# A change to a kernel

A Trainium2 kernel in raw Bass. Each change is traced through the code before it is run; then its result is given, and at the end why.

## The inputs

From the reference program:

~~~python
D_MODEL = 1024
BATCH = 1
SEQ = 256
DEPTH = 2
HEAD_DIM = 64
N_MIXERS = 4
N_HEADS = D_MODEL // (N_MIXERS * HEAD_DIM)
W_A = N_HEADS * HEAD_DIM
W_B = N_HEADS * HEAD_DIM
W_C = N_HEADS * HEAD_DIM
W_D = N_HEADS * HEAD_DIM
D_MIX = W_A + W_B + W_C + W_D
IN_COLS = 3 * W_A + 2 * W_B + 3 * W_C + 3 * W_D
MOBA_BLOCK = 256
MOBA_TOPK = 3
MOBA_Q_CHUNK = 32
SGU_CHUNK = 128
CONV_WIDTH = 3
DILATED_PATTERNS = ((128, 1), (512, 4), (2048, 16))
D_FF = 2816
N_EXPERTS = 8
TOP_K = 2
MOE_BLOCK = 256
N_DENSE = (DEPTH + 1) // 2
N_MOE = DEPTH // 2
RMS_EPS = 1e-6
LN_EPS = 1e-5
ATTN_SCALE = HEAD_DIM ** -0.5
kernel_name = 'hybrid_moba_sgu_conv_dilated_moe_block'
_drawn_inputs = setup_inputs
def setup_inputs(seed: int = 0) -> dict:
    key = jax.random.key(seed)
    ks = jax.random.split(key, 18)
    def nrm(k, shape, scale):
        return jax.random.normal(k, shape, jnp.float32) * scale
    return {
        'x': nrm(ks[0], (BATCH, SEQ, D_MODEL), 1.0),
        'g_mix': 1.0 + nrm(ks[1], (DEPTH, D_MODEL), 0.02),
        'w_in': nrm(ks[2], (DEPTH, D_MODEL, IN_COLS), D_MODEL ** -0.5),
        'sgu_ln_g': 1.0 + nrm(ks[3], (DEPTH, W_B), 0.02),
        'sgu_w': nrm(ks[4], (DEPTH, N_HEADS, SGU_CHUNK, SGU_CHUNK), SGU_CHUNK ** -0.5),
        'sgu_b': nrm(ks[5], (DEPTH, N_HEADS, SGU_CHUNK), 0.02),
        'conv_w': nrm(ks[6], (DEPTH, CONV_WIDTH, W_C), CONV_WIDTH ** -0.5),
        'w_out': nrm(ks[7], (DEPTH, D_MIX, D_MODEL), D_MIX ** -0.5),
        'g_ffn': 1.0 + nrm(ks[8], (DEPTH, D_MODEL), 0.02),
        'dense_w_gate': nrm(ks[9], (N_DENSE, D_MODEL, D_FF), D_MODEL ** -0.5),
        'dense_w_up': nrm(ks[10], (N_DENSE, D_MODEL, D_FF), D_MODEL ** -0.5),
        'dense_w_down': nrm(ks[11], (N_DENSE, D_FF, D_MODEL), D_FF ** -0.5),
        'router_w': nrm(ks[12], (N_MOE, D_MODEL, N_EXPERTS), D_MODEL ** -0.5),
        'moe_w_gate': nrm(ks[13], (N_MOE, N_EXPERTS, D_MODEL, D_FF), D_MODEL ** -0.5),
        'moe_w_up': nrm(ks[14], (N_MOE, N_EXPERTS, D_MODEL, D_FF), D_MODEL ** -0.5),
        'moe_w_down': nrm(ks[15], (N_MOE, N_EXPERTS, D_FF, D_MODEL), D_FF ** -0.5),
        'g_final': 1.0 + nrm(ks[16], (D_MODEL,), 0.02),
    }
def setup_inputs(seed=0):
    import zlib
    import numpy as np
    out = dict(_drawn_inputs(seed))
    spreads = {}
    factors = {'sgu_ln_g': 3.694, 'sgu_b': 3.52, 'g_final': 2.862}
    for name, (base, spread) in spreads.items():
        noise = np.random.default_rng([zlib.crc32(name.encode()), seed]).standard_normal(out[name].shape)
        drawn = base * np.exp(spread * noise) if base else spread * noise
        out[name] = __import__('jax').numpy.asarray(drawn.astype(out[name].dtype))
    for name, factor in factors.items():
        out[name] = (out[name] * factor).astype(out[name].dtype)
    return out
~~~

## The kernel

This version passes the check below. Parts that the changes do not touch are left out, as marked.

~~~python
from contextlib import ExitStack
import concourse.bass as bass
from concourse import mybir
P = 128
TOK = 256
T = TOK // P
D = 1024
KD = D // P
F = 2816
GC = F // 4
HC = GC // 2
UE = 4 * GC
NE = 8
H, DH = 4, 64
W = H * DH
RING = 3
FH = F // 2 // P
C_E, C_IOTA, C_MA, C_MD, C_U, C_ONE, C_CAUS, C_TIE = 0, 258, 386, 642, 898, 1026, 1154, 1282
C_ALL = C_TIE + 64
U_IN, U_OUT, U_DENSE, U_MOE = (0, 39), (11, 50), 15, 54
ORDER = (0, 1, 8, 9, 4, 3, 6, 7, 2, 10, 5)
DENSE = ([(w, 0, i) for i in range(4) for w in "gu"] + [("g", 1, 0), ("u", 1, 0), ("g", 1, 1), ("u", 1, 1),
         ("d", 0, 0), ("d", 0, 1), ("g", 1, 2), ("u", 1, 2), ("g", 1, 3), ("u", 1, 3), ("d", 0, 2), ("d", 0, 3)]
         + [("d", 1, i) for i in range(4)])
U_EXPERT = 24
FAR = 1000.0
T_USES = 8
PASS_USES = NE * T_USES
T_BANK = (4, 5) * 3 + (4, 5, 0, 1, 2, 3)
def flat_pieces(uu, quarters=11, total=4 * FH):
    q0, out = quarters * uu, []
    q, end = q0, min(q0 + quarters, total)
    while q < end:
        n = 2 if q % 2 == 0 and q + 1 < end else 1
        out.append(((q - q0) * 256, q // 4, (q % 4) // 2, (q % 2) * 256, 256 * n))
        q += n
    return out
def build(nc, x, g_mix, w_in, sgu_ln_g, sgu_w, sgu_b, conv_w, w_out, g_ffn, dense_w_gate, dense_w_up, dense_w_down,
          router_w, moe_w_gate, moe_w_up, moe_w_down, g_final, consts, out):
    f32, f32r, i32 = mybir.dt.float32, mybir.dt.float32r, mybir.dt.int32
    ALU, ACT, AX = mybir.AluOpType, mybir.ActivationFunctionType, mybir.AxisListType
    ctx = ExitStack()
    with ctx:
        def sb(name, shape, dt=f32, stack=ctx):
            return stack.enter_context(nc.sbuf_tensor(name, shape, dt))
        def sem(name):
            return ctx.enter_context(nc.semaphore(name))
        raw = sb("raw", [P, RING, UE])
        whi = sb("whi", [P, RING, UE], f32r)
        wlo = sb("wlo", [P, RING, UE], f32r)
        xs = sb("xs", [P, T, D])
        hThi = sb("hThi", [P, KD, TOK], f32r)
        hTlo = sb("hTlo", [P, KD, TOK], f32r)
# ... lines 54 to 88 left out
        sel = sb("sel", [P, T, P], f32r)
# ... lines 90 to 93 left out
        y_hi, y_lo = hThi[:, :, P:TOK], hTlo[:, :, P:TOK]
        aTf = z[:, 0, 0:KD * TOK].rearrange("p (k n) -> p k n", k=KD)
        ps = ctx.enter_context(nc.psum_tensor("ps", [P, 8, 512], f32))
# ... lines 97 to 99 left out
        raw_in = [sem(f"raw_in{i}") for i in range(RING + 1)]
        hi_ready, lo_ready = sem("hi_ready"), sem("lo_ready")
        unit_used = sem("unit_used")
        x_in = [sem("x_in0"), sem("x_in1")]
        e_in, cst_in, gain_in, wr_in = sem("e_in"), sem("cst_in"), sem("gain_in"), sem("wr_in")
        tri_ready = sem("tri_ready")
        mixc_in, sgw_in = sem("mixc_in"), sem("sgw_in")
# ... lines 107 to 120 left out
        h_split, hTf_ready, lg_filled, lg_ready = sem("h_split"), sem("hTf_ready"), sem("lg_filled"), sem("lg_ready")
# ... lines 122 to 125 left out
        t_filled = [sem("t_filled0"), sem("t_filled1")]
        t_freed = [sem("t_freed0"), sem("t_freed1")]
        a_hi = sem("a_hi")
        a_filled, a_freed = sem("a_filled"), sem("a_freed")
        g_filled, g_freed = sem("g_filled"), sem("g_freed")
        m_silu, m_mul, m_yhi, m_y = sem("m_silu"), sem("m_mul"), sem("m_yhi"), sem("m_y")
        c_filled, c_read = sem("c_filled"), sem("c_read")
# ... lines 133 to 137 left out
        def raw_slot(n):
            m = n - U_MOE
            s = m % (RING + 1) if m >= 0 else n % RING
            count = n // RING + 1 if m < 0 else m // (RING + 1) + 1 + (U_MOE // RING if s < RING else 0)
            return s, (raw[:, s, :] if s < RING else raw3[:]), count
        def tp_group(q, b):
            return (0, 2, 1, 3)[b] if q in (1, 4) else b
        def tp_bank(q, b):
            return (2 if q == 3 else 4) + tp_group(q, b)
        gather_bank = (2, 3, 0, 1)
        block = ctx.enter_context(nc.Block())
        x_t = x[0].rearrange("(t p) d -> p t d", p=P)
        out_t = out[0].rearrange("(t p) d -> p t d", p=P)
        def block_src(w, kh, g):
            return w.rearrange("(k p) n -> p k n", p=P)[:, 4 * kh:4 * kh + 4, g * GC:(g + 1) * GC]
        def blk(slot_ap):
            return slot_ap.rearrange("p (k n) -> p k n", k=4)
        @block.sync
        def _(sp):
            def load(n, src, off, block_unit=False):
                s, slot, _ = raw_slot(n)
                if n - U_MOE == RING:
                    sp.wait_ge(y_ready, 14)
                else:
                    sp.wait_ge(lo_ready, off + (n - (RING if n - U_MOE < RING else RING + 1) + 1))
                sp.dma_start(blk(slot) if block_unit else slot, src).then_inc(raw_in[s], 16)
            def gain_load(src, q):
                if q:
                    sp.wait_ge(xg_ready, 4 * q)
                sp.dma_start(gain[:], src.partition_broadcast(P)).then_inc(gain_in, 16)
            def column_load(n, w, rows, c0, width):
                v = w.rearrange("(k p) n -> p k n" if rows == KD else "(p k) n -> p k n", p=P)[:, :, c0:c0 + width]
                s = n % RING
                if n >= RING:
                    sp.wait_ge(lo_ready, n - RING + 1)
                dst = raw[:, s, 0:rows * width].rearrange("p (k n) -> p k n", k=rows)
                sp.dma_start(dst, v).then_inc(raw_in[s], 16)
            def mixer_constants(l):
                if l:
                    sp.wait_ge(y_ready, l * 7)
                sp.dma_start(convb[:], conv_w[l].partition_broadcast(P)).then_inc(mixc_in, 16)
                sp.dma_start(lngb[:], sgu_ln_g[l].partition_broadcast(P)).then_inc(mixc_in, 16)
                sp.dma_start(sgb[:], sgu_b[l].rearrange("g t -> t g"), allow_slow_non_contiguous=True).then_inc(mixc_in, 16)
            def mixer_sgu(l):
                sp.dma_start(sgw[:], sgu_w[l].rearrange("g t s -> t g s")).then_inc(sgw_in, 16)
            def w_in_loads(l, a, b):
                for i in range(a, b):
                    column_load(U_IN[l] + i, w_in[l], KD, ORDER[i] * W, W)
            def w_out_loads(l):
                for i in range(4):
                    column_load(U_OUT[l] + i, w_out[l], KD, i * 256, 256)
            sp.dma_start(cst[:, 0:C_IOTA], consts[:, 0:C_IOTA]).then_inc(e_in, 16)
            gain_load(g_mix[0], 0)
            for half in range(2):
                cols = slice(half * D // 2, (half + 1) * D // 2)
                sp.dma_start(xs[:, :, cols], x_t[:, :, cols]).then_inc(x_in[half], 16)
            w_in_loads(0, 0, 2)
            sp.dma_start(cst[:, C_IOTA:C_ALL], consts[:, C_IOTA:C_ALL]).then_inc(cst_in, 16)
            w_in_loads(0, 2, 3)
            mixer_sgu(0)
# ... lines 198 to 217 left out
            def one(e):
                return slice(e, e + 1) if isinstance(e, int) else bass.ds(e, 1)
# ... lines 220 to 242 left out
            sp.wait_ge(out_done, 16 * T)
        @block.scalar
        def _(act):
            def split(n, off=0, rounds=0):
                s, (rs, slot, count) = n % RING, raw_slot(n)
                act.wait_ge(raw_in[rs], 16 * count + rounds * 16)
                if n >= RING:
                    act.wait_ge(unit_used, off + (n - RING + 1))
                nc.scalar.activation(whi[:, s, :], slot, ACT.Copy).then_inc(hi_ready, 1)
            def split_w(n, width):
                s = n % RING
                act.wait_ge(raw_in[s], 16 * (n // RING + 1))
                if n >= RING:
                    act.wait_ge(unit_used, n - RING + 1)
                nc.scalar.activation(whi[:, s, 0:width], raw[:, s, 0:width], ACT.Copy).then_inc(hi_ready, 1)
            def hi_part(q, b):
                act.wait_ge(tp_filled, 4 * q + b + 1)
                g = tp_group(q, b)
                nc.scalar.activation(hThi[:, 2 * g:2 * g + 2, :],
                                     ps[:, tp_bank(q, b), :].rearrange("p (k n) -> p k n", k=2), ACT.Copy).then_inc(tp_hi, 1)
            def root_table():
                act.wait_ge(warm, 1)
                nc.scalar.activation(small[:, 31:32], small[:, 30:31], ACT.Sqrt).then_inc(act_step, 1)
            def squares(q, piece, cols):
                for t in range(T):
                    if q or piece or t:
                        act.wait_ge(ss_ready, 4 * q + 2 * piece + t)
                    c = 32 * piece + t
                    nc.scalar.activation(yb[:, cols], xs[:, t, cols], ACT.Square, accum_out=small[:, c:c + 1]).then_inc(ss_ready, 1)
            def root(q):
                act.wait_ge(v_ready, q + 1)
                nc.scalar.activation(small[:, 4:6], small[:, 2:4], ACT.Sqrt).then_inc(sd_ready, 1)
            def norm(q, tq, done, count, left, first=0, part=hi_part):
                root_table()
                act.wait_ge(done, count - 1)
                squares(q, 0, slice(0, 3 * D // 4))
                if left:
                    act.wait_ge(unit_used, left)
                for b in range(first, 3):
                    part(tq, b)
                act.wait_ge(done, count)
                squares(q, 1, slice(3 * D // 4, D))
                part(tq, 3)
                root(q)
            def aTf_part(q, b):
                act.wait_ge(tp_filled, 4 * q + b + 1)
                nc.scalar.activation(aTf[:, 2 * b:2 * b + 2, :],
                                     ps[:, tp_bank(q, b), :].rearrange("p (k n) -> p k n", k=2), ACT.Copy).then_inc(hTf_ready, 1)
# ... lines 291 to 359 left out
                            nc.scalar.activation(acts[half][:, t, g * HC:(g + 1) * HC], ps[:, t, 0:HC], ACT.Silu,
                                                 scale=small[:, 6 + t:7 + t]).then_inc(d_silu, 1)
            root_table()
            for b in range(4):
                hi_part(0, b)
            for n in range(2):
                split_w(n, KD * 256)
            squares(0, 0, slice(0, 3 * D // 4))
            squares(0, 1, slice(3 * D // 4, D))
            root(0)
# ... lines 370 to 384 left out
            def gather_copy(count, part):
                act.wait_ge(g_filled, count)
                dst = (hThi, hTlo)[part // 2][:, 4 * (part % 2):4 * (part % 2) + 4, 0:P]
                nc.scalar.activation(dst, ps[:, gather_bank[part], :].rearrange("p (k n) -> p k n", k=4),
                                     ACT.Copy).then_inc(g_freed, 1)
            def expert(base, off, rounds, uses, use_off, k, k0, last):
                use = uses
                for i in range(5, 29):
                    if i % 4 == 1 and i < 20:
                        g = (i - 5) // 4
                        act.wait_ge(unit_used, off + (base + 4 * g + 2))
                        nc.scalar.activation(
                            act_b[:, g * GC:(g + 1) * GC].rearrange("p (h n) -> p h n", h=2),
                            ps[:, 0:2, 0:HC], ACT.Silu).then_inc(m_silu, 1)
                    if not (last and i >= U_EXPERT):
                        split(base + i, off, rounds)
                    if i == 7:
                        for t in range(T):
                            b = use % 2
                            act.wait_ge(t_filled[b], use_off + (use // 2 + 1))
                            nc.scalar.activation(selT[:, t, :], ps[:, 6 + b, 0:P], ACT.Copy).then_inc(t_freed[b], 1)
                            use += 1
                    for j in {12: (0,), 13: (1,), 14: (2,), 19: (3,), 20: (4, 5)}.get(i, ()):
                        half, jj = divmod(j, 3)
                        m = min(4, FH - 4 * jj)
                        if j in (3, 4):
                            bank = j - 3
                            act.wait_ge(a_filled, k * 2 + (2 * k0 + j - 2))
                        else:
                            bank = 6 + use % 2
                            act.wait_ge(t_filled[use % 2], use_off + (use // 2 + 1))
                            use += 1
                        c0 = (half * FH + 4 * jj) * P
                        nc.scalar.activation(aThi[:, c0:c0 + m * P], ps[:, bank, 0:m * P], ACT.Copy).then_inc(a_hi, 1)
                    if not last and 22 <= i < 26:
                        gather_copy(k * 4 + (4 * k0 + i - 17), i - 22)
                    if i == 26:
                        act.wait_ge(unit_used, off + (base + U_EXPERT))
                        nc.scalar.activation(y_hi, ps[:, 4:6, :].rearrange("p b (k n) -> p (b k) n", n=P), ACT.Copy).then_inc(m_yhi, 1)
            def experts(p):
                base, uses = U_MOE + p * NE * U_EXPERT, p * PASS_USES
                if p:
                    for i in range(3):
                        split(base + i)
                for k in range(4):
                    gather_copy(4 * NE * p + k + 1, k)
                for i in range(3, 5):
                    split(base + i)
                with act.Fori(0, NE - 1) as e:
                    nc.scalar.activation(small[:, 31:32], small[:, 30:31], ACT.Silu).then_inc(act_step, 1)
                    expert(base, e * U_EXPERT, e * (U_EXPERT // (RING + 1)), uses, e * (T_USES // 2), e, NE * p, False)
                e = NE - 1
                expert(base + e * U_EXPERT, 0, 0, uses + e * T_USES, 0, e, NE * p, True)
# ... lines 438 to 454 left out
        def _(dve):
            steps = [0]
            def link(ins):
                steps[0] += 1
                ins.then_inc(dve_step, 1)
                dve.wait_ge(dve_step, steps[0])
            def split(n, off=0, width=UE):
                s, (_, slot, _) = n % RING, raw_slot(n)
                dve.wait_ge(hi_ready, off + (n + 1))
                nc.vector.tensor_tensor(wlo[:, s, 0:width], slot[:, 0:width], whi[:, s, 0:width].bitcast(f32),
                                        ALU.subtract).then_inc(lo_ready, 1)
            def inverse_root(v, sd, r, t1, step, done=None):
                step(nc.vector.reciprocal(r, sd))
                step(nc.vector.tensor_tensor(t1, r, r, ALU.mult))
                step(nc.vector.scalar_tensor_tensor(t1, t1, -0.5, v, ALU.mult, ALU.mult))
                last = nc.vector.scalar_tensor_tensor(r, t1, 1.5, r, ALU.add, ALU.mult)
                if done is None:
                    step(last)
                else:
                    last.then_inc(done, 1)
            def gained(q, xg, b):
                if b == 0:
                    dve.wait_ge(gain_in, 16 * (q + 1))
                if q == 0:
                    dve.wait_ge(x_in[b // 2], 16)
                sl = slice(b * 256, (b + 1) * 256)
                nc.vector.tensor_tensor(xg[:, :, sl], xs[:, :, sl], gain[:, sl].unsqueeze(1).to_broadcast([P, T, 256]),
                                        ALU.mult).then_inc(xg_ready, 1)
            def norm(q, tq):
                if tq is not None:
                    for b in range(4):
                        lo_part(tq, b)
                if q == 0:
                    for n in range(2):
                        split(n, width=KD * 256)
                dve.wait_ge(ss_ready, 4 * q + 4)
                link(nc.vector.tensor_tensor(small[:, 2:4], small[:, 0:2], small[:, 32:34], ALU.add))
                nc.vector.tensor_scalar(small[:, 2:4], small[:, 2:4], 1.0 / D, 1e-6, ALU.mult, ALU.add).then_inc(v_ready, 1)
                dve.wait_ge(sd_ready, q + 1)
                inverse_root(small[:, 2:4], small[:, 4:6], small[:, 6:8], small[:, 12:14], link, rs_ready)
            def lo_part(q, b):
                dve.wait_ge(tp_hi, 4 * q + b + 1)
                g = tp_group(q, b)
                nc.vector.tensor_tensor(hTlo[:, 2 * g:2 * g + 2, :],
                                        ps[:, tp_bank(q, b), :].rearrange("p (k n) -> p k n", k=2),
                                        hThi[:, 2 * g:2 * g + 2, :].bitcast(f32),
                                        ALU.subtract).then_inc(tp_lo, 1)
            def heads(ap):
                return ap.unsqueeze(2).to_broadcast([P, H, DH])
            def per_head(ap):
                return ap.rearrange("p (h c) -> p h c", h=H)
# ... lines 506 to 508 left out
                def tap(j):
                    return convb[:, j:j + 1, :].to_broadcast([P, T, W])
# ... lines 511 to 615 left out
                            dve.wait_ge(d_added, 4 + g + 1)
                            gained(2, ymix, g)
            nc.vector.memset(small[:, 30:31], 1.0).then_inc(warm, 1)
            for b in range(4):
                gained(0, ymix, b)
            norm(0, 0)
            split(2, width=KD * 256)
# ... lines 623 to 656 left out
            def select(e):
                for t in range(T):
                    nc.vector.tensor_scalar(sel[:, t, :], iota, slot[:, t, bass.ds(e, 1)], None,
                                            ALU.is_equal).then_inc(sel_ready, 1)
# ... lines 661 to 672 left out
            def a_lo(j, use, seen):
                half, jj = divmod(j, 3)
                m = min(4, FH - 4 * jj)
                bank, done = (j - 3, a_freed) if j in (3, 4) else (6 + use % 2, t_freed[use % 2])
                dve.wait_ge(a_hi, seen)
                c0 = (half * FH + 4 * jj) * P
                nc.vector.tensor_tensor(aTlo[:, c0:c0 + m * P], ps[:, bank, 0:m * P],
                                        aThi[:, c0:c0 + m * P].bitcast(f32), ALU.subtract).then_inc(done, 1)
            def combine_add(bank, part, e, done):
                t, half = divmod(part, 2)
                xpart = xs[:, t, half * 512:(half + 1) * 512]
                nc.vector.scalar_tensor_tensor(xpart, ps[:, bank, :], gate[:, t, bass.ds(e, 1)], xpart,
                                               ALU.mult, ALU.add).then_inc(done, 1)
            def expert(base, off, uses, use_off, e, k, k0, last):
                use = uses
                for i in range(5, 29):
                    if i in (6, 10, 14, 18):
                        g = (i - 6) // 4
                        dve.wait_ge(m_silu, k * 4 + (4 * k0 + g + 1))
                        dve.wait_ge(unit_used, off + (base + 4 * g + 4))
                        a = act_b[:, g * GC:(g + 1) * GC].rearrange("p (h n) -> p h n", h=2)
                        nc.vector.tensor_tensor(a, ps[:, 2:4, 0:HC], a, ALU.mult).then_inc(m_mul, 1)
                    if not (last and i >= U_EXPERT):
                        split(base + i, off)
                    if i == 5:
                        use += 2
                    for j in {12: (0,), 13: (1,), 14: (2,), 19: (3,), 20: (4, 5)}.get(i, ()):
                        a_lo(j, use, k * 6 + (6 * k0 + j + 1))
                        use += j not in (3, 4)
                    if i == 15 and not last:
                        select(e + 1)
                    if i == 26:
                        dve.wait_ge(m_yhi, k + (k0 + 1))
                        nc.vector.tensor_tensor(y_lo, ps[:, 4:6, :].rearrange("p b (k n) -> p (b k) n", n=P), y_hi.bitcast(f32),
                                                ALU.subtract).then_inc(m_y, 1)
                    if i == 27:
                        for part in range(2):
                            dve.wait_ge(t_filled[use % 2], use_off + (use // 2 + 1))
                            combine_add(6 + use % 2, part, e, t_freed[use % 2])
                            use += 1
                    if i == 28:
                        for part in (2, 3):
                            dve.wait_ge(c_filled, k * 2 + (2 * k0 + part - 1))
                            combine_add(2 + part, part, e, c_read)
            def experts(p):
                base, uses = U_MOE + p * NE * U_EXPERT, p * PASS_USES
                if p:
                    select(0)
                for i in range(0 if p else 2, 3):
                    split(base + i)
                for i in range(3, 5):
                    split(base + i)
                with dve.Fori(0, NE - 1) as e:
                    expert(base, e * U_EXPERT, uses, e * (T_USES // 2), e, e, NE * p, False)
                e = NE - 1
                expert(base + e * U_EXPERT, 0, uses + e * T_USES, 0, e, e, NE * p, True)
# ... lines 729 to 745 left out
            def flink(ins):
                last_step[0] += 1
                ins.then_inc(f_step, 1)
                dve.wait_ge(f_step, last_step[0])
# ... lines 750 to 759 left out
        def _(pe):
            def mm(out_ap, lhsT, rhs, start, stop):
                return nc.tensor.matmul(out_ap, lhsT, rhs, start=start, stop=stop)
            def keep_clock(n):
                for _ in range(n):
                    mm(ps[:, 3, 0:HC], whi[:, U_MOE % RING, 0:P], whi[:, U_MOE % RING, 0:HC], True, True)
            def block_unit(n, kh, banks, tiles, off=0):
                s = n % RING
                pe.wait_ge(lo_ready, off + (n + 1))
                for k in range(4):
                    kk = 4 * kh + k
                    first, lastk = kk == 0, kk == KD - 1
                    for t in range(tiles):
                        xh, xl = (h[:, kk, t * P:(t + 1) * P] for h in (hThi, hTlo))
                        for lhsT, w, st, en in ((xh, whi, first, False), (xh, wlo, False, False), (xl, whi, False, lastk)):
                            for h in range(2):
                                c0 = k * GC + h * HC
                                ins = mm(ps[:, banks[t] + h, 0:HC], lhsT, w[:, s, c0:c0 + HC], st, en)
                ins.then_inc(unit_used, 1)
            def flat_unit(n, pieces, hi, lo, banks, tiles, is_first, is_last, off=0):
                s = n % RING
                pe.wait_ge(lo_ready, off + (n + 1))
                for c in sorted({pc[1] for pc in pieces}):
                    row = [pc for pc in pieces if pc[1] == c]
                    for t in range(tiles):
                        for lhsT, w, part in ((hi(c, t), whi, 0), (hi(c, t), wlo, 1), (lo(c, t), whi, 2)):
                            for o, _, half, col, wd in row:
                                ins = mm(ps[:, banks[t] + half, col:col + wd], lhsT, w[:, s, o:o + wd],
                                         is_first(c) and part == 0, is_last(c) and part == 2)
                ins.then_inc(unit_used, 1)
# ... lines 790 to 800 left out
            def parts_of(q):
                def wait(t, j):
                    if t == 0 and j % 2 == 0:
                        pe.wait_ge(tp_lo, 4 * q + j // 2 + 1)
                return wait
            def x_hi(k, t):
                return hThi[:, k, t * P:(t + 1) * P]
            def x_lo(k, t):
                return hTlo[:, k, t * P:(t + 1) * P]
            def transposes(q, b, rows):
                for k in range(2):
                    for t in range(T):
                        c0 = (2 * tp_group(q, b) + k) * P
                        ins = nc.tensor.transpose(ps[:, tp_bank(q, b), (k * T + t) * P:(k * T + t + 1) * P],
                                                  rows[:, t, c0:c0 + P], ident)
                ins.then_inc(tp_filled, 1)
            def x_transposes(q, norm_q, b, rows):
                pe.wait_ge(xg_ready, 4 * norm_q + b + 1)
                transposes(q, b, rows)
            def route(b):
                pe.wait_ge(hTf_ready, b + 1)
                for t in range(T):
                    for k in (2 * b, 2 * b + 1):
                        ins = mm(ps[:, t, 0:NE], aTf[:, k, t * P:(t + 1) * P], wr[:, k, :], k == 0, k == KD - 1)
                return ins
            def mixer(l):
                def y_transposes(b):
                    pe.wait_ge(y_ready, 7 * l + (2, 3, 5, 7)[b])
                    transposes(3 * l + 1, b, ymix)
# ... lines 830 to 849 left out
                def spatial_columns():
                    pe.wait_ge(sgw_masked, l + 1)
                    for g in range(H):
                        ins = nc.tensor.transpose(ps[:, 2, g * P:(g + 1) * P], sgm[:, g, :], ident)
                    ins.then_inc(sgT_filled, 1)
# ... lines 855 to 987 left out
            def room(use, use_off):
                if use >= 2:
                    pe.wait_ge(t_freed[use % 2], use_off + use // 2)
            def read(use, use_off):
                pe.wait_ge(t_freed[use % 2], use_off + (use // 2 + 1))
            def gather(part):
                h = (hhi, hlo)[part // 2]
                for k in range(4):
                    for t in range(T):
                        ins = mm(ps[:, gather_bank[part], k * P:(k + 1) * P], h[:, t, (4 * (part % 2) + k) * P:(4 * (part % 2) + k + 1) * P], sel[:, t, :],
                                 t == 0, t == 1)
                ins.then_inc(g_filled, 1)
            def combine(bank, part, done):
                t, half = divmod(part, 2)
                for y, first in ((y_hi, True), (y_lo, False)):
                    ins = mm(ps[:, bank, :], selT[:, t, :], y[:, 4 * half:4 * half + 4, :], first, not first)
                ins.then_inc(done, 1)
            def a_columns(j, use, use_off):
                half, jj = divmod(j, 3)
                if j in (3, 4):
                    bank, done = j - 3, a_filled
                else:
                    bank, done = 6 + use % 2, t_filled[use % 2]
                    room(use, use_off)
                a = act_b[:, half * FH * P:(half + 1) * FH * P]
                for c in range(min(4, FH - 4 * jj)):
                    ins = nc.tensor.transpose(ps[:, bank, c * P:(c + 1) * P], a[:, 4 * jj + c::FH], ident)
                ins.then_inc(done, 1)
            def moe_unit(i, base, off, uses, use_off):
                n = base + i
                if i % U_EXPERT < 16:
                    j = i % U_EXPERT
                    b0 = (0, 2)[(j % 4) // 2]
                    block_unit(n, j % 2, (b0,), 1, off)
                else:
                    half, uu = divmod(i - 16, 4)
                    flat_unit(n, flat_pieces(uu), lambda c, t: aThi[:, (half * FH + c) * P:(half * FH + c + 1) * P],
                              lambda c, t: aTlo[:, (half * FH + c) * P:(half * FH + c + 1) * P], (4,), 1,
                              lambda c: half == 0 and c == 0, lambda c: half == 1 and c == FH - 1, off)
            def expert(base, off, uses, use_off, k, k0, last):
                use = uses
                for i in range(2, 24 if last else 26):
                    g = (i // 4) % 6
                    if i % 4 == 0 and (i < 16 or i == 24):
                        pe.wait_ge(m_silu, k * 4 + (4 * k0 + (g if i < 16 else 4)))
                    if i in (6, 10, 14):
                        pe.wait_ge(m_mul, k * 4 + (4 * k0 + g))
                    if i == 16:
                        for j in range(3):
                            read(uses + 2 + j, use_off)
                    if i == 20:
                        pe.wait_ge(a_freed, k * 2 + (2 * k0 + 2))
                        read(uses + 5, use_off)
                    if i == 24:
                        pe.wait_ge(g_freed, k * 4 + (4 * k0 + 8))
                    moe_unit(i, base, off, uses, use_off)
                    if i == 4:
                        for t in range(T):
                            room(use, use_off)
                            nc.tensor.transpose(ps[:, 6 + use % 2, 0:P], sel[:, t, :].bitcast(f32), ident).then_inc(t_filled[use % 2], 1)
                            use += 1
                    if i == 9:
                        pe.wait_ge(m_mul, k * 4 + (4 * k0 + 2))
                    if i == 16:
                        pe.wait_ge(m_mul, k * 4 + (4 * k0 + 4))
                    for j in {9: (0,), 10: (1,), 11: (2,), 16: (3,), 17: (4, 5)}.get(i, ()):
                        a_columns(j, use, use_off)
                        use += j not in (3, 4)
                    if not last and 19 <= i < 23:
                        if i == 19:
                            pe.wait_ge(sel_ready, k * 2 + (2 * k0 + 4))
                        if i == 21:
                            pe.wait_ge(a_freed, k * 2 + (2 * k0 + 2))
                        gather(i - 19)
                    if i == 25 or (last and i == 23):
                        pe.wait_ge(m_y, k + (k0 + 1))
                        for part in range(2):
                            room(use, use_off)
                            combine(6 + use % 2, part, t_filled[use % 2])
                            use += 1
                        for part in (2, 3):
                            combine(2 + part, part, c_filled)
            def experts(p):
                base, uses = U_MOE + p * NE * U_EXPERT, p * PASS_USES
                pe.wait_ge(sel_ready, 2 * NE * p + 2)
                for k in range(4):
                    if k == 2 and not p:
                        pe.wait_ge(h_split, 4)
                    gather(k)
                pe.wait_ge(g_freed, 4 * NE * p + 4)
                for i in range(2):
                    moe_unit(i, base, 0, 0, 0)
                with pe.Fori(0, NE - 1) as e:
                    expert(base, e * U_EXPERT, uses, e * (T_USES // 2), e, NE * p, False)
                e = NE - 1
                expert(base + e * U_EXPERT, 0, uses + e * T_USES, 0, e, NE * p, True)
# ... lines 1084 to 1088 left out
_INS = ['x', 'g_mix', 'w_in', 'sgu_ln_g', 'sgu_w', 'sgu_b', 'conv_w', 'w_out', 'g_ffn', 'dense_w_gate', 'dense_w_up',
        'dense_w_down', 'router_w', 'moe_w_gate', 'moe_w_up', 'moe_w_down', 'g_final']
_OUTS = [((1, 256, 1024), 'float32')]
# ... lines 1092 to 1108 left out
def kernel(**inputs):
# ... lines 1110 to 1115 left out
    for name, a in [(n, inputs[n]) for n in _INS] + [('consts', _constants(_np))]:
        a = _np.ascontiguousarray(a)
        arrays[f"in_{name}_dram"] = a
        args.append(nc.dram_tensor(f"in_{name}_dram", a.shape, _mybir.dt.from_np(a.dtype), kind="ExternalInput").ap())
    for i, (shape, dtype) in enumerate(_OUTS):
        dt = _mybir.dt.from_np(_np.dtype(dtype))
        args.append(nc.dram_tensor(f"out_{i}_dram", shape, dt, kind="ExternalOutput").ap())
# ... lines 1123 to 1126 left out
~~~

## The check

Each version is built for the chip and then run in the instruction-level simulator with its race detector on. The run must end, and the outputs must be finite and agree with the reference within bounds. A version can fail by a data race, a semaphore race, a deadlock, NaN or inf, wrong values, a read of memory that it has not written, or a refusal by the build. The simulator fills memory that was never written with NaN and refuses most reads of bytes that still belong to an earlier tile. The race detector takes semaphore waits and drains, with what follows from them, as order. Queue order serves between TensorE's matmuls and transposes, except in the row-tile case below; on another engine it does not order a compute instruction's write after an earlier compute instruction's read, whatever the distance. It also counts as data races, when nothing orders them, two engines on one PSUM bank and 32-partition quadrant, reads included; two matmuls from different row tiles of one tiling mode into one bank and quadrant; and two Pool instructions in which different Q7 cores both read or both write the same 16 partitions, the cores being counted from each operand's start partition. A wait on an engine's compute instruction covers its earlier compute instructions. Most reads of SBUF or PSUM bytes last written under another tensor's name are refused, padding included.

## Change 1, to the kernel above

~~~diff
--- before.py
+++ after.py
@@ -24,6 +24,7 @@
          + [("d", 1, i) for i in range(4)])
 U_EXPERT = 24
 FAR = 1000.0
+LAST_PART = 7 * 256
 T_USES = 8
 PASS_USES = NE * T_USES
 T_BANK = (4, 5) * 3 + (4, 5, 0, 1, 2, 3)
@@ -100,6 +101,7 @@
         raw_in = [sem(f"raw_in{i}") for i in range(RING + 1)]
         hi_ready, lo_ready = sem("hi_ready"), sem("lo_ready")
         unit_used = sem("unit_used")
+        last_hi, last_lo = sem("last_hi"), sem("last_lo")
         x_in = [sem("x_in0"), sem("x_in1")]
         e_in, cst_in, gain_in, wr_in = sem("e_in"), sem("cst_in"), sem("gain_in"), sem("wr_in")
         tri_ready = sem("tri_ready")
@@ -144,7 +146,6 @@
             return (0, 2, 1, 3)[b] if q in (1, 4) else b
         def tp_bank(q, b):
             return (2 if q == 3 else 4) + tp_group(q, b)
-        gather_bank = (2, 3, 0, 1)
         block = ctx.enter_context(nc.Block())
         x_t = x[0].rearrange("(t p) d -> p t d", p=P)
         out_t = out[0].rearrange("(t p) d -> p t d", p=P)
@@ -187,11 +188,12 @@
                 for i in range(4):
                     column_load(U_OUT[l] + i, w_out[l], KD, i * 256, 256)
             sp.dma_start(cst[:, 0:C_IOTA], consts[:, 0:C_IOTA]).then_inc(e_in, 16)
+            w_in_loads(0, 0, 1)
             gain_load(g_mix[0], 0)
             for half in range(2):
                 cols = slice(half * D // 2, (half + 1) * D // 2)
                 sp.dma_start(xs[:, :, cols], x_t[:, :, cols]).then_inc(x_in[half], 16)
-            w_in_loads(0, 0, 2)
+            w_in_loads(0, 1, 2)
             sp.dma_start(cst[:, C_IOTA:C_ALL], consts[:, C_IOTA:C_ALL]).then_inc(cst_in, 16)
             w_in_loads(0, 2, 3)
             mixer_sgu(0)
@@ -243,12 +245,14 @@
             sp.wait_ge(out_done, 16 * T)
         @block.scalar
         def _(act):
-            def split(n, off=0, rounds=0):
+            def split(n, off=0, rounds=0, first_part=0):
                 s, (rs, slot, count) = n % RING, raw_slot(n)
                 act.wait_ge(raw_in[rs], 16 * count + rounds * 16)
                 if n >= RING:
                     act.wait_ge(unit_used, off + (n - RING + 1))
-                nc.scalar.activation(whi[:, s, :], slot, ACT.Copy).then_inc(hi_ready, 1)
+                if first_part:
+                    nc.scalar.activation(whi[:, s, 0:first_part], slot[:, 0:first_part], ACT.Copy).then_inc(last_hi, 1)
+                nc.scalar.activation(whi[:, s, first_part:], slot[:, first_part:], ACT.Copy).then_inc(hi_ready, 1)
             def split_w(n, width):
                 s = n % RING
                 act.wait_ge(raw_in[s], 16 * (n // RING + 1))
@@ -360,10 +364,10 @@
                             nc.scalar.activation(acts[half][:, t, g * HC:(g + 1) * HC], ps[:, t, 0:HC], ACT.Silu,
                                                  scale=small[:, 6 + t:7 + t]).then_inc(d_silu, 1)
             root_table()
+            split_w(0, KD * 256)
             for b in range(4):
                 hi_part(0, b)
-            for n in range(2):
-                split_w(n, KD * 256)
+            split_w(1, KD * 256)
             squares(0, 0, slice(0, 3 * D // 4))
             squares(0, 1, slice(3 * D // 4, D))
             root(0)
@@ -385,7 +389,7 @@
             def gather_copy(count, part):
                 act.wait_ge(g_filled, count)
                 dst = (hThi, hTlo)[part // 2][:, 4 * (part % 2):4 * (part % 2) + 4, 0:P]
-                nc.scalar.activation(dst, ps[:, gather_bank[part], :].rearrange("p (k n) -> p k n", k=4),
+                nc.scalar.activation(dst, ps[:, part, :].rearrange("p (k n) -> p k n", k=4),
                                      ACT.Copy).then_inc(g_freed, 1)
             def expert(base, off, rounds, uses, use_off, k, k0, last):
                 use = uses
@@ -397,7 +401,7 @@
                             act_b[:, g * GC:(g + 1) * GC].rearrange("p (h n) -> p h n", h=2),
                             ps[:, 0:2, 0:HC], ACT.Silu).then_inc(m_silu, 1)
                     if not (last and i >= U_EXPERT):
-                        split(base + i, off, rounds)
+                        split(base + i, off, rounds, LAST_PART if last and i == U_EXPERT - 1 else 0)
                     if i == 7:
                         for t in range(T):
                             b = use % 2
@@ -408,7 +412,7 @@
                         half, jj = divmod(j, 3)
                         m = min(4, FH - 4 * jj)
                         if j in (3, 4):
-                            bank = j - 3
+                            bank = j - 1
                             act.wait_ge(a_filled, k * 2 + (2 * k0 + j - 2))
                         else:
                             bank = 6 + use % 2
@@ -420,7 +424,9 @@
                         gather_copy(k * 4 + (4 * k0 + i - 17), i - 22)
                     if i == 26:
                         act.wait_ge(unit_used, off + (base + U_EXPERT))
-                        nc.scalar.activation(y_hi, ps[:, 4:6, :].rearrange("p b (k n) -> p (b k) n", n=P), ACT.Copy).then_inc(m_yhi, 1)
+                        for half in range(2):
+                            nc.scalar.activation(y_hi[:, 4 * half:4 * half + 4, :],
+                                                 ps[:, 4 + half, :].rearrange("p (k n) -> p k n", n=P), ACT.Copy).then_inc(m_yhi, 1)
             def experts(p):
                 base, uses = U_MOE + p * NE * U_EXPERT, p * PASS_USES
                 if p:
@@ -458,10 +464,10 @@
                 steps[0] += 1
                 ins.then_inc(dve_step, 1)
                 dve.wait_ge(dve_step, steps[0])
-            def split(n, off=0, width=UE):
+            def split(n, off=0, width=UE, start=0):
                 s, (_, slot, _) = n % RING, raw_slot(n)
                 dve.wait_ge(hi_ready, off + (n + 1))
-                nc.vector.tensor_tensor(wlo[:, s, 0:width], slot[:, 0:width], whi[:, s, 0:width].bitcast(f32),
+                nc.vector.tensor_tensor(wlo[:, s, start:width], slot[:, start:width], whi[:, s, start:width].bitcast(f32),
                                         ALU.subtract).then_inc(lo_ready, 1)
             def inverse_root(v, sd, r, t1, step, done=None):
                 step(nc.vector.reciprocal(r, sd))
@@ -485,8 +491,7 @@
                     for b in range(4):
                         lo_part(tq, b)
                 if q == 0:
-                    for n in range(2):
-                        split(n, width=KD * 256)
+                    split(1, width=KD * 256)
                 dve.wait_ge(ss_ready, 4 * q + 4)
                 link(nc.vector.tensor_tensor(small[:, 2:4], small[:, 0:2], small[:, 32:34], ALU.add))
                 nc.vector.tensor_scalar(small[:, 2:4], small[:, 2:4], 1.0 / D, 1e-6, ALU.mult, ALU.add).then_inc(v_ready, 1)
@@ -616,6 +621,7 @@
                             dve.wait_ge(d_added, 4 + g + 1)
                             gained(2, ymix, g)
             nc.vector.memset(small[:, 30:31], 1.0).then_inc(warm, 1)
+            split(0, width=KD * 256)
             for b in range(4):
                 gained(0, ymix, b)
             norm(0, 0)
@@ -673,13 +679,12 @@
             def a_lo(j, use, seen):
                 half, jj = divmod(j, 3)
                 m = min(4, FH - 4 * jj)
-                bank, done = (j - 3, a_freed) if j in (3, 4) else (6 + use % 2, t_freed[use % 2])
+                bank, done = (j - 1, a_freed) if j in (3, 4) else (6 + use % 2, t_freed[use % 2])
                 dve.wait_ge(a_hi, seen)
                 c0 = (half * FH + 4 * jj) * P
                 nc.vector.tensor_tensor(aTlo[:, c0:c0 + m * P], ps[:, bank, 0:m * P],
                                         aThi[:, c0:c0 + m * P].bitcast(f32), ALU.subtract).then_inc(done, 1)
-            def combine_add(bank, part, e, done):
-                t, half = divmod(part, 2)
+            def combine_add(bank, t, half, e, done):
                 xpart = xs[:, t, half * 512:(half + 1) * 512]
                 nc.vector.scalar_tensor_tensor(xpart, ps[:, bank, :], gate[:, t, bass.ds(e, 1)], xpart,
                                                ALU.mult, ALU.add).then_inc(done, 1)
@@ -692,7 +697,14 @@
                         dve.wait_ge(unit_used, off + (base + 4 * g + 4))
                         a = act_b[:, g * GC:(g + 1) * GC].rearrange("p (h n) -> p h n", h=2)
                         nc.vector.tensor_tensor(a, ps[:, 2:4, 0:HC], a, ALU.mult).then_inc(m_mul, 1)
-                    if not (last and i >= U_EXPERT):
+                    if last and i == U_EXPERT - 1:
+                        s, (_, slot, _) = (base + i) % RING, raw_slot(base + i)
+                        first = slice(0, LAST_PART)
+                        dve.wait_ge(last_hi, k0 // NE + 1)
+                        nc.vector.tensor_tensor(wlo[:, s, first], slot[:, first], whi[:, s, first].bitcast(f32),
+                                                ALU.subtract).then_inc(last_lo, 1)
+                        split(base + i, off, start=LAST_PART)
+                    elif not (last and i >= U_EXPERT):
                         split(base + i, off)
                     if i == 5:
                         use += 2
@@ -702,18 +714,18 @@
                     if i == 15 and not last:
                         select(e + 1)
                     if i == 26:
-                        dve.wait_ge(m_yhi, k + (k0 + 1))
-                        nc.vector.tensor_tensor(y_lo, ps[:, 4:6, :].rearrange("p b (k n) -> p (b k) n", n=P), y_hi.bitcast(f32),
-                                                ALU.subtract).then_inc(m_y, 1)
-                    if i == 27:
-                        for part in range(2):
-                            dve.wait_ge(t_filled[use % 2], use_off + (use // 2 + 1))
-                            combine_add(6 + use % 2, part, e, t_freed[use % 2])
-                            use += 1
-                    if i == 28:
-                        for part in (2, 3):
-                            dve.wait_ge(c_filled, k * 2 + (2 * k0 + part - 1))
-                            combine_add(2 + part, part, e, c_read)
+                        for half in range(2):
+                            dve.wait_ge(m_yhi, k * 2 + (2 * k0 + half + 1))
+                            quarter = slice(4 * half, 4 * half + 4)
+                            nc.vector.tensor_tensor(y_lo[:, quarter, :], ps[:, 4 + half, :].rearrange("p (k n) -> p k n", n=P),
+                                                    y_hi[:, quarter, :].bitcast(f32), ALU.subtract).then_inc(m_y, 1)
+                    if i in (27, 28):
+                        half = i - 27
+                        dve.wait_ge(t_filled[use % 2], use_off + (use // 2 + 1))
+                        combine_add(6 + use % 2, 0, half, e, t_freed[use % 2])
+                        use += 1
+                        dve.wait_ge(c_filled, k * 2 + (2 * k0 + half + 1))
+                        combine_add(4 + half, 1, half, e, c_read)
             def experts(p):
                 base, uses = U_MOE + p * NE * U_EXPERT, p * PASS_USES
                 if p:
@@ -763,24 +775,39 @@
             def keep_clock(n):
                 for _ in range(n):
                     mm(ps[:, 3, 0:HC], whi[:, U_MOE % RING, 0:P], whi[:, U_MOE % RING, 0:HC], True, True)
-            def block_unit(n, kh, banks, tiles, off=0):
+            def block_unit(n, kh, bank, off=0):
                 s = n % RING
                 pe.wait_ge(lo_ready, off + (n + 1))
                 for k in range(4):
                     kk = 4 * kh + k
-                    first, lastk = kk == 0, kk == KD - 1
-                    for t in range(tiles):
-                        xh, xl = (h[:, kk, t * P:(t + 1) * P] for h in (hThi, hTlo))
-                        for lhsT, w, st, en in ((xh, whi, first, False), (xh, wlo, False, False), (xl, whi, False, lastk)):
-                            for h in range(2):
-                                c0 = k * GC + h * HC
-                                ins = mm(ps[:, banks[t] + h, 0:HC], lhsT, w[:, s, c0:c0 + HC], st, en)
+                    xh, xl = (h[:, kk, 0:P] for h in (hThi, hTlo))
+                    for lhsT, w, st, en in ((xh, whi, kk == 0, False), (xh, wlo, False, False), (xl, whi, False, kk == KD - 1)):
+                        for h in range(2):
+                            c0 = k * GC + h * HC
+                            ins = mm(ps[:, bank + h, 0:HC], lhsT, w[:, s, c0:c0 + HC], st, en)
                 ins.then_inc(unit_used, 1)
-            def flat_unit(n, pieces, hi, lo, banks, tiles, is_first, is_last, off=0):
+            def first_block_unit(n, lo_parts):
                 s = n % RING
-                pe.wait_ge(lo_ready, off + (n + 1))
+                pe.wait_ge(lo_ready, n + 1)
+                for w in (whi, wlo, None):
+                    if w is None:
+                        lo_parts()
+                    for k in range(4):
+                        for h in range(2):
+                            c0 = k * GC + h * HC
+                            lhsT, wt = (hTlo, whi) if w is None else (hThi, w)
+                            ins = mm(ps[:, h, 0:HC], lhsT[:, k, 0:P], wt[:, s, c0:c0 + HC], w is whi and k == 0, False)
+                ins.then_inc(unit_used, 1)
+            def flat_unit(n, pieces, hi, lo, banks, tiles, is_first, is_last, off=0, passes=None):
+                s = n % RING
+                if passes is None:
+                    pe.wait_ge(lo_ready, off + (n + 1))
+                else:
+                    pe.wait_ge(last_lo, passes)
                 for c in sorted({pc[1] for pc in pieces}):
                     row = [pc for pc in pieces if pc[1] == c]
+                    if passes is not None and row[0][0] == LAST_PART:
+                        pe.wait_ge(lo_ready, off + (n + 1))
                     for t in range(tiles):
                         for lhsT, w, part in ((hi(c, t), whi, 0), (hi(c, t), wlo, 1), (lo(c, t), whi, 2)):
                             for o, _, half, col, wd in row:
@@ -994,18 +1021,17 @@
                 h = (hhi, hlo)[part // 2]
                 for k in range(4):
                     for t in range(T):
-                        ins = mm(ps[:, gather_bank[part], k * P:(k + 1) * P], h[:, t, (4 * (part % 2) + k) * P:(4 * (part % 2) + k + 1) * P], sel[:, t, :],
+                        ins = mm(ps[:, part, k * P:(k + 1) * P], h[:, t, (4 * (part % 2) + k) * P:(4 * (part % 2) + k + 1) * P], sel[:, t, :],
                                  t == 0, t == 1)
                 ins.then_inc(g_filled, 1)
-            def combine(bank, part, done):
-                t, half = divmod(part, 2)
+            def combine(bank, t, half, done):
                 for y, first in ((y_hi, True), (y_lo, False)):
                     ins = mm(ps[:, bank, :], selT[:, t, :], y[:, 4 * half:4 * half + 4, :], first, not first)
                 ins.then_inc(done, 1)
             def a_columns(j, use, use_off):
                 half, jj = divmod(j, 3)
                 if j in (3, 4):
-                    bank, done = j - 3, a_filled
+                    bank, done = j - 1, a_filled
                 else:
                     bank, done = 6 + use % 2, t_filled[use % 2]
                     room(use, use_off)
@@ -1013,17 +1039,16 @@
                 for c in range(min(4, FH - 4 * jj)):
                     ins = nc.tensor.transpose(ps[:, bank, c * P:(c + 1) * P], a[:, 4 * jj + c::FH], ident)
                 ins.then_inc(done, 1)
-            def moe_unit(i, base, off, uses, use_off):
+            def moe_unit(i, base, off, passes=None):
                 n = base + i
                 if i % U_EXPERT < 16:
                     j = i % U_EXPERT
-                    b0 = (0, 2)[(j % 4) // 2]
-                    block_unit(n, j % 2, (b0,), 1, off)
+                    block_unit(n, j % 2, (0, 2)[(j % 4) // 2], off)
                 else:
                     half, uu = divmod(i - 16, 4)
                     flat_unit(n, flat_pieces(uu), lambda c, t: aThi[:, (half * FH + c) * P:(half * FH + c + 1) * P],
                               lambda c, t: aTlo[:, (half * FH + c) * P:(half * FH + c + 1) * P], (4,), 1,
-                              lambda c: half == 0 and c == 0, lambda c: half == 1 and c == FH - 1, off)
+                              lambda c: half == 0 and c == 0, lambda c: half == 1 and c == FH - 1, off, passes)
             def expert(base, off, uses, use_off, k, k0, last):
                 use = uses
                 for i in range(2, 24 if last else 26):
@@ -1040,7 +1065,7 @@
                         read(uses + 5, use_off)
                     if i == 24:
                         pe.wait_ge(g_freed, k * 4 + (4 * k0 + 8))
-                    moe_unit(i, base, off, uses, use_off)
+                    moe_unit(i, base, off, k0 // NE + 1 if last and i == U_EXPERT - 1 else None)
                     if i == 4:
                         for t in range(T):
                             room(use, use_off)
@@ -1060,23 +1085,25 @@
                             pe.wait_ge(a_freed, k * 2 + (2 * k0 + 2))
                         gather(i - 19)
                     if i == 25 or (last and i == 23):
-                        pe.wait_ge(m_y, k + (k0 + 1))
-                        for part in range(2):
+                        for half in range(2):
+                            pe.wait_ge(m_y, k * 2 + (2 * k0 + half + 1))
                             room(use, use_off)
-                            combine(6 + use % 2, part, t_filled[use % 2])
+                            combine(6 + use % 2, 0, half, t_filled[use % 2])
                             use += 1
-                        for part in (2, 3):
-                            combine(2 + part, part, c_filled)
+                            combine(4 + half, 1, half, c_filled)
             def experts(p):
                 base, uses = U_MOE + p * NE * U_EXPERT, p * PASS_USES
                 pe.wait_ge(sel_ready, 2 * NE * p + 2)
-                for k in range(4):
-                    if k == 2 and not p:
-                        pe.wait_ge(h_split, 4)
-                    gather(k)
-                pe.wait_ge(g_freed, 4 * NE * p + 4)
-                for i in range(2):
-                    moe_unit(i, base, 0, 0, 0)
+                def gather_parts(two):
+                    for k in two:
+                        gather(k)
+                    pe.wait_ge(g_freed, 4 * NE * p + two[1] + 1)
+                def lo_parts():
+                    pe.wait_ge(h_split, 4)
+                    gather_parts((2, 3))
+                gather_parts((0, 1))
+                first_block_unit(base, lo_parts)
+                moe_unit(1, base, 0)
                 with pe.Fori(0, NE - 1) as e:
                     expert(base, e * U_EXPERT, uses, e * (T_USES // 2), e, NE * p, False)
                 e = NE - 1
~~~

### Trace

**1. The hunks, in order.**
- `LAST_PART = 7 * 256` = 1792; new semaphores `last_hi`, `last_lo`.
- `gather_bank` removed: gather part k goes to PSUM bank k (was 2,3,0,1).
- SP: the unit 0 load moves ahead of the gain load.
- ACT: `split` gets `first_part`; `split_w(0)` moves before `hi_part`; `gather_copy` reads bank `part`; a-columns j=3,4 move to banks 2,3; `y_hi` is copied in two halves.
- DVE: `split` gets `start`; `split(0)` moves before `gained`; `a_lo` banks move; the last unit is split in two; `y_lo` is done by halves; combine adds are ordered by half.
- PE: `block_unit` takes one bank; new `first_block_unit`; `flat_unit` gets `passes`; combine runs by half; the start of `experts` is reordered.

**2. Start-up reorder.** Does any engine wait on something queued behind it?
- SP issues unit 0 into `raw[:,0,0:2048]`, +16 on `raw_in[0]`.
- DVE does the memset (`warm`=1), then `split(0)`, which waits `hi_ready`>=1.
- ACT `root_table` waits `warm`, then `split_w(0)` waits `raw_in[0]`>=16 and raises `hi_ready` to 1.
- DVE goes on to `gained`, PE transposes, and ACT `hi_part` waits `tp_filled`. `split_w(1)` gives 2, and DVE `split(1)` in `norm` waits 2, after its `lo_part`s, which need only `hi_part`.

`lo_ready` still counts units in the order 0, 1, 2. No cycle.

**3. Divided last unit.** i=23 of the last expert has half=1, uu=3.
- `flat_pieces(3)` runs q=33..43 (FH=11). It gives (0,c8,half 0,col 256,256), (256,c8,half 1,512), (768,c9), (1280,c9), (1792,c10), (2304,c10). Chunk 10 starts at exactly 1792, so `row[0][0] == LAST_PART` fires there, and chunks 8 and 9 end at 1792.
- ACT writes `whi` 0:1792 (`last_hi`), then 1792:2816 (`hi_ready`). DVE waits `last_hi`>=p+1, writes `wlo` 0:1792 (`last_lo`), then waits `hi_ready`>=n+1 for the rest.
- PE waits `last_lo`>=p+1, which carries `last_hi`, then `lo_ready`>=n+1 before chunk 10.

Could DVE overwrite `wlo` still read by unit n-3? ACT waits `unit_used` n-2 before the first part, and `last_hi` carries that. One `hi_ready` and one `lo_ready` per unit remain, so the other counts hold. `k0 // NE + 1` is p+1, and each pass increments once.

**4. Banks of j=3,4 and of the gathers inside an expert.**
- j=3 writes bank 2 at i=16 and j=4 writes bank 3 at i=17. Units 14 and 15 wrote banks 2,3, and DVE read them for g=3. PE has `if i == 16: pe.wait_ge(m_mul, ... + 4)` ahead of the columns, so that read is over. ACT and DVE both use `j - 1`.
- Gather 0 writes bank 0 at i=19 and gather 1 bank 1 at i=20. Their last reader is Silu g=3. DVE waited `m_silu` 4 before `m_mul` 4, which PE has waited.
- Gather 2 writes bank 2 at i=21, behind `a_freed` 2k+2k0+2, meaning both DVE reads are done. ACT's reads come before those through `a_hi`. Gather 3 follows.
- The next expert's unit 0 (bank 0) waits `g_freed` +8, all four copies; unit 2 (bank 2) is behind that.

The exchange is consistent on all three engines.

**5. Start of `experts`.** Gathers 0,1 now hit banks 0,1, where `route` left the logits in `ps[:, t, 0:NE]`. Can those still be read? PE first waits `sel_ready` >= 2, and the selection is computed from the logits, so their reading precedes it. The rest of the routing code is left out; whether anything else reads banks 0,1 there is not shown.

Then `g_freed`>=2 puts `hThi` parts 0,1 in place and releases banks 0,1. `first_block_unit` waits `lo_ready`>=55 for n=54. Does this starve? For p=0, DVE's `experts` starts at `split(base+2)`, so units 0 and 1 were split earlier. Nothing before that can need gathers 2,3, whose only effect is ACT's `gather_copy` in `experts`. For p>0 ACT splits three units first.

Passes: `whi` over k=0..3, starting only at k=0, once in each of banks 0 and 1; `wlo` accumulating; then `lo_parts`: `h_split`>=4, gathers 2,3 into banks 2,3, `g_freed`>=4; then `hTlo` by `whi`. By the Trainium skill's PSUM page `first_mm` clears only its own bank, so the open sums in 0,1 survive. The final pass has start False, as `w` is None. Unit 1 (kh=1) continues with start False, and `unit_used` rises once.

**6. y by halves.** Per expert `m_yhi` and `m_y` rise by 2, and waits are `k*2 + (2*k0 + half + 1)`. Expert 0: 1, 2; expert 3: 7, 8; expert 7: 15, 16.
- ACT copies bank 4 into `y_hi[:,0:4]`, then bank 5 into 4:8. Operands are [128,4,128] on both sides.
- PE half 0: after `m_y` 1, combine t=0 into bank 6 (use 6) and t=1 into bank 4. Both readers of bank 4 are done, since DVE waited `m_yhi`. ACT or DVE may still be on bank 5, a different bank. Half 1 writes bank 5 only after `m_y` 2.
- `room(6)` needs three frees on bank 6 and `room(7)` three on bank 7, all made by ACT selT copies and DVE `a_lo` through i=20.

Overwriting y in the next expert: ACT waits that expert's `unit_used` 24, later on PE than the combine. Ordered.

**7. Combine adds.** DVE i=27: `t_filled`, add (t0,h0); `c_filled` 2k+2k0+1, add (t1,h0) from bank 4. i=28: add (t0,h1), then +2 and (t1,h1) from bank 5. PE produces in the same order. Does DVE's `split(28)` ahead of them block? It needs unit 25 used, which PE finishes before combining. The next flat unit on banks 4,5 is at i=16, behind `m_mul` increments that follow these adds on DVE.

The order between `t_freed` and `c_read` has changed: the first `c_read` no longer implies (t0,h1). The final norm's waits lie in left-out lines and the diff does not touch them. A wait on the final count of both `t_freed` and `c_read` still holds; a wait on an intermediate `c_read` would not. That stays undecided.

**8. Signatures.** `block_unit` lost `tiles`; its only printed caller is `moe_unit`. The dense code is partly left out, but its Silu reads `ps[:, t, 0:HC]`, one 352-column result per token tile, which is not `block_unit`'s two-bank output. `flat_unit` keeps `banks, tiles` and adds a defaulted argument. `moe_unit`, `combine`, `combine_add` match at each printed call, and no printed `gather_bank` use remains.

**9. Weighing.** No printed line fails. The riskiest new access is PE reading `wlo` and `whi` of the last unit before the whole unit is split, closed by `pe.wait_ge(last_lo, passes)` with chunk 10 starting at 1792. The open risk is an unseen tail that relied on the old add order, which would be a data race on `xs`. The forecast is a pass.

Verdict before the run: it passes the check (chance of passing: 80 in 100).

### Result

The version failed with a data race.

~~~text
PsumBankConflict: PSUM bank conflict (core 0): PE WRITE(ps) and the earlier DVE READ(ps) both use PSUM bank 7, partitions 0-31, and nothing orders them: the earlier instruction is DVE instruction #318 and engine PE is only synchronized with DVE instructions through #317.
Prior Instruction I-2479 : DVE TensorScalarPtr wait:S[t_filled1]>=R[DVE_tmp_2391] out=[dt.float32@xs_set+512:[[2048, 128], [1, 512]]] in=[dt.float32@ps_set+3584:[[4096, 128], [1, 512]], dt.float32@rt_set:R[DVE_tmp_2464][[256, 128], [1, 1]], dt.float32@xs_set+512:[[2048, 128], [1, 512]]] op0=AluOpType.mult reverse0=False op1=AluOpType.add reverse1=False apply_transpose=False is_tensor_scalar_addr=False is_scalar_tensor_tensor=True is_tensor_tensor_scan=False negate_second_output=False  update:S[t_freed1]++1
Current Instruction I-6434 :  PE Matmult out=[dt.float32@ps_set+3584:[[4096, 128], [1, 128]]] in=[dt.float32@cst_set+2:[[1346, 128], [1, 128]], dt.float32@sel_set+128:[[256, 128], [1, 128]]] start_tensor_calc=True stop_tensor_calc=True is_transpose=True tile_size=(128, 128) tile_position=(0, 0)  update:S[t_filled1]++1
~~~

## Trying a fix

The message sets a PE transpose of `sel[:, 1, :]` into bank 7 (offset 3584 = 7 * 512) against DVE #318, the add of `ps` bank 7 into `xs+512`, which is t=0, half=1. The transpose is use 1, at i=4 of an expert in the `Fori`. `room` emits no wait there, since `use >= 2` is false when `uses` is 0, although `use_off` counts earlier experts. PE's cover was `lo_ready` for unit 4, raised by the previous expert's `split(base + 28)`. Both bank 6 and 7 adds used to run at i=27, before that split. `if i in (27, 28)` puts the bank 7 add behind it. A repair can make PE wait for the previous expert's frees. `room` can do that: each bank is freed four times per expert, matching `e * (T_USES // 2)`, and the halves order stays. Bank 6 gets the same explicit wait.

~~~diff
--- before.py
+++ after.py
@@ -1014,6 +1014,5 @@
             pe.wait_ge(h_split, 2)
             def room(use, use_off):
-                if use >= 2:
-                    pe.wait_ge(t_freed[use % 2], use_off + use // 2)
+                pe.wait_ge(t_freed[use % 2], use_off + use // 2)
             def read(use, use_off):
                 pe.wait_ge(t_freed[use % 2], use_off + (use // 2 + 1))
~~~

Uses 0 and 1 now wait for 4e frees of their bank: trivially true at e=0, and from e=1 including the combine add. The last expert already waits this way. No cycle arises: the DVE add needs only combines and unit 25, which PE issues before the next expert. The next free of either bank follows PE's wait. The remaining risk is a left-out tail that used the old order of `c_read` and the t=0 adds. Chance of passing: 83 in 100.

The patched version passed the check.

The run confirms the cause and the order that `room` now gives; the patched version was not run on a chip. The patch cures the fault. Use 0's wait repeats what `lo_ready` gave, and PE can no longer pass `i == 4` before the bank 7 add. The forecast's "needs only combines and unit 25" holds for PE's work alone: the add also stands behind `split(base + 28)`, which waits for ACT's `hi_ready`. The tail risk named there was a guess at left-out lines, and the run showed no fault from it.

## Why change 1 failed

The rule comes from the check and the message: two engines on one PSUM bank and quadrant need an order, reads included. Before the change DVE's program order supplied it: both t=0 adds preceded the `split` whose `lo_ready` PE's unit 4 waits for, so no wait on `t_freed` was needed.

A chip is exposed too: by the Trainium skill's PSUM page an overlap raises `PSUM_COLLISION` and corrupts the read. Unit 4's matmuls stand between PE's wait and the transpose, but they do not order DVE's read.

The trace in hindsight. Step 7 went wrong. It asked of i=28 only "Does DVE's `split(28)` ahead of them block?" and looked for the next writer of banks 4,5, never of banks 6,7. Moving a read past a `lo_ready` increment removes it from what that increment proves.

Step 6 counted the frees for `room(6)` and `room(7)`, correctly, but did not look at `room` for uses 0 and 1, with which the next expert reuses banks 6 and 7. Step 9's "No printed line fails." is therefore false: the lines that race are all printed.

Step 7's open worry about an intermediate `c_read` did not become a fault: the patched version keeps the changed order of adds and passes.

To carry over. When a PSUM read moves past an instruction whose semaphore another engine waits on, find the bank's next access by another engine, in the code that follows and in the following loop trip, and check which wait still covers the read. A guard such as `if use >= 2` must be evaluated for the first uses of a looped body, where it may leave out the wait on every trip.
